# A change to a kernel

A Trainium2 kernel in raw Bass. Each change is traced through the code before it is run; then its result is given, and at the end why.

## The inputs

From the reference program:

~~~python
D_MODEL = 1024
BATCH = 1
SEQ = 256
DEPTH = 2
DEC_BATCH = 1
DEC_SEQ = 1024
PAST_LEN = 128
HEAD_DIM = 64
D_MIX = D_MODEL
D_DIL = 3 * D_MIX // 8
D_NA = D_MIX // 4
D_CONV = D_MIX - D_DIL - D_NA
N_DIL_HEADS = D_DIL // HEAD_DIM
N_NA_HEADS = D_NA // HEAD_DIM
D_IN = 3 * D_MIX
CONV_WIDTH = 3
DIL_BRANCHES = ((128, 1), (512, 4), (2048, 16))
DIL_BLOCK = 128
GRID_W = 64
NA_ROWS = 8
NA_COLS = 16
NA_COL_BLOCK = 16
NA_KEY_COLS = 32
ROPE_THETA = 10000.0
D_FF = -(-8 * D_MODEL // (3 * 256)) * 256
RMS_EPS = 1e-6
kernel_name = 'hybrid_bidir_conv_dilated_natten_encoder'
_drawn_inputs = setup_inputs
def setup_inputs(seed: int = 0) -> dict:
    key = jax.random.key(seed)
    ks = jax.random.split(key, 14)
    nrm = lambda k, shape, scale: jax.random.normal(k, shape, jnp.float32) * scale
    gain = lambda k: 1.0 + 0.05 * jax.random.normal(k, (DEPTH, D_MODEL), jnp.float32)
    return {
        'x_prompt': nrm(ks[0], (BATCH, SEQ, D_MODEL), 1.0),
        'x_sample': nrm(ks[1], (DEC_BATCH, DEC_SEQ, D_MODEL), 1.0),
        'g_pre_mix': gain(ks[2]),
        'w_in': nrm(ks[3], (DEPTH, D_MODEL, D_IN), D_MODEL ** -0.5),
        'conv_w': nrm(ks[4], (DEPTH, CONV_WIDTH, D_CONV), CONV_WIDTH ** -0.5),
        'rpb': nrm(ks[5], (DEPTH, N_NA_HEADS, 2 * NA_ROWS - 1, 2 * NA_COLS - 1), 0.2),
        'w_out': nrm(ks[6], (DEPTH, D_MIX, D_MODEL), D_MIX ** -0.5),
        'g_post_mix': gain(ks[7]),
        'g_pre_ffn': gain(ks[8]),
        'w_gate': nrm(ks[9], (DEPTH, D_MODEL, D_FF), D_MODEL ** -0.5),
        'w_up': nrm(ks[10], (DEPTH, D_MODEL, D_FF), D_MODEL ** -0.5),
        'w_down': nrm(ks[11], (DEPTH, D_FF, D_MODEL), D_FF ** -0.5),
        'g_post_ffn': gain(ks[12]),
    }
def setup_inputs(seed=0):
    import zlib
    import numpy as np
    out = dict(_drawn_inputs(seed))
    spreads = {}
    factors = {}
    for name, (base, spread) in spreads.items():
        noise = np.random.default_rng([zlib.crc32(name.encode()), seed]).standard_normal(out[name].shape)
        drawn = base * np.exp(spread * noise) if base else spread * noise
        out[name] = __import__('jax').numpy.asarray(drawn.astype(out[name].dtype))
    for name, factor in factors.items():
        out[name] = (out[name] * factor).astype(out[name].dtype)
    return out
~~~

## The kernel

This version passes the check below. Parts that the changes do not touch are left out, as marked.

~~~python
from contextlib import ExitStack
import numpy as np
import concourse.bass as bass
from concourse import mybir
F32 = mybir.dt.float32
F32R = mybir.dt.float32r
ALU = mybir.AluOpType
ACT = mybir.ActivationFunctionType
P = 128
DEPTH = 2
D = 1024
KT = D // P
S_SAMPLE, S_PROMPT = 1024, 256
T = S_SAMPLE + S_PROMPT
CHUNKS = ((0, 512), (512, 512), (1024, 256))
NCH = len(CHUNKS)
TILES = T // P
HD = 64
D_DIL, D_NA, D_CONV = 384, 256, 384
# ... lines 20 to 26 left out
SCALE = HD ** -0.5
DIL_UNITS = [(i, h, 0, 8) for i in range(8) for h in range(2)] + \
# ... lines 29 to 37 left out
NA_UNITS = [(i, h) + na_keys(i) for i in range(TILES) for h in range(2)]
def quads(nkt):
    return [(a, min(4, nkt - a)) for a in range(0, nkt, 4)]
N_DQ = sum(len(quads(u[3])) for u in DIL_UNITS)
N_NQ = sum(len(quads(u[3])) for u in NA_UNITS)
NU = len(DIL_UNITS)
ATT = dict(scored=NU, masked=NU, exped=NU, pv=NU, o_tmp=NU, recip=NU, y=NU, yt=TILES, yb=TILES,
# ... lines 45 to 63 stand in the diff
STEPS = ((), (0, 1), (2, 3), (4, 5), (6,), (7,), (8,), ())
ALL_STEPS = tuple(range(KT + 1))
def squares_out():
    order = []
    for c in range(NCH):
# ... lines 69 to 78 left out
        self.sq = {e: n for n, e in enumerate(order)}
# ... lines 80 to 84 left out
SQ_IN = Squares([("x", c, k) for c in range(NCH) for k in range(KT)])
EVENT = {("y", c): 2 * c for c in range(NCH)} | {("x", c): 2 * c + 1 for c in range(NCH)}
EVENT_IN = {("x", c): c for c in range(NCH)}
START = dict.fromkeys(("sq", "part", "sumd", "rooted", "rstd", "xh", "xl"), 0)
# ... lines 89 to 100 left out
    def after(self, section, times=1):
        return self.body(section, times)
    def body(self, section, it):
        new = At.__new__(At)
        new.names = self.names
        new.base = {k: self.base[k] + it * PER[section].get(SAME.get(k, k), 0)
                    if PER[section].get(SAME.get(k, k), 0) else self.base[k] for k in self.names}
        return new
# ... lines 109 to 124 left out
def build(nc, x, w_in, w_out, w_gate, w_up, w_down, gains, conv_w, rpb, tables, small, mixed, out):
    with ExitStack() as ctx:
        at = [SCRATCH]
        def place(name, shape, dt=F32, offset=None):
            size = int(np.prod(shape[1:])) * 4
            if offset is None:
                offset, at[0] = at[0], at[0] + (size + 31) // 32 * 32
            return nc.alloc_sbuf_tensor_at(name, shape, dt, offset=offset)
        XH = place("XH", [P, KT, T], F32R)
        XL = place("XL", [P, KT, T], F32R)
# ... lines 135 to 137 left out
        WH, WL = [], []
        for s in range(4):
            WH.append(place(f"WH{s}", [P, KT, P], F32R))
            WL.append(place(f"WL{s}", [P, KT, P], F32R))
# ... lines 142 to 152 stand in the diff
        OT = place("OT", [P, 2, HD])
        YN = place("YN", [P, 2, P])
        QS = [place(f"QS{h}", [P, T], F32R) for h in range(2)]
        KH = [place(f"KH{h}", [P, T], F32R) for h in range(2)]
        KL = [place(f"KL{h}", [P, T], F32R) for h in range(2)]
        TA = place("TA", [P, T + 4])
        TB = place("TB", [P, T + 4])
# ... lines 160 to 164 left out
        tab = at[0]
# ... lines 166 to 169 left out
        PTH = [place("PTH0", [P, 2, 4, P], F32R, offset=w3),
               place("PTH1", [P, 2, 4, P], F32R, offset=tab - 8192)]
        PTL = [place("PTL0", [P, 2, 4, P], F32R, offset=w3 + 4096),
               place("PTL1", [P, 2, 4, P], F32R, offset=tab - 4096)]
        at[0] = base
# ... lines 175 to 185 left out
        at[0] = past_norms
# ... lines 187 to 195 left out
        PS = ctx.enter_context(nc.psum_tensor("PS", [P, 8, 512], F32))
        def sem(name):
            return ctx.enter_context(nc.semaphore(name))
        s_consts = sem("consts")
        s_xin = sem("xin")
# ... lines 201 to 206 stand in the diff
        s_load0 = sem("load0")
        s_load1 = sem("load1")
        s_load2 = sem("load2")
        s_gained = sem("gained")
        s_hi = sem("hi")
        s_lo = sem("lo")
        s_group = sem("group")
        s_drained = sem("drained")
        s_xh = sem("xh")
        s_xl = sem("xl")
        s_sq = sem("sq")
        s_part = sem("part")
        s_sumd = sem("sumd")
        s_rooted = sem("rooted")
# ... lines 221 to 223 left out
        s_cell = sem("cell")
        s_swap = sem("swap")
        s_stack_hi = sem("stack_hi")
        s_stack_lo = sem("stack_lo")
        s_mask_may = sem("mask_may")
        s_clear_may = sem("clear_may")
        s_vt = sem("vt")
        s_vh = sem("vh")
        s_vl = sem("vl")
        s_scored = sem("scored")
# ... lines 234 to 244 left out
        s_yout = sem("yout")
        s_mload = sem("mload")
        s_mhi = sem("mhi")
        s_mlo = sem("mlo")
# ... lines 249 to 256 left out
        s_convolved = sem("convolved")
        s_cout = sem("cout")
# ... lines 259 to 266 left out
        block = ctx.enter_context(nc.Block())
        @block.sync
        def _(sp):
            sp.dma_start(EYE[:, :], small).then_inc(s_consts, 16)
            for i in range(TILES):
                sp.dma_start(XIN[:, i, :], x[i * P:(i + 1) * P, :]).then_inc(s_xin, 16)
            def load(at, k, matrix, L, col, ring=0):
                slot = (ring + k) % 3
                sp.wait_ge(s_lo, at["lo"] + (k - 2))
                src = wv[matrix][bass.ds(L, 1), :, :, bass.ds(col, P)]
                sp.dma_start(RAW[slot][:, :, :], src.rearrange("l p t n -> (l p) t n")) \
                    .then_inc(loads[slot], 16)
            def load_down(at, k, L, row):
                slot = (1 + k) % 3
                sp.wait_ge(s_lo, at["lo"] + (k - 2))
                sp.dma_start(RAW[slot][:, :, :].rearrange("p t n -> p (t n)"),
                             w_down[bass.ds(L, 1), bass.ds(row, P), :]
# ... lines 284 to 308 stand in the diff
                        for h in range(2):
                            sp.dma_start(
# ... lines 311 to 319 stand in the diff
                        sp.wait_ge(s_cout, 16 * at["cout"])
                    else:
                        sp.wait_ge(s_mlo, at["mlo"] + 8 * c)
# ... lines 323 to 329 stand in the diff
                with sp.Fori(0, 10) as j:
                    b = at.body("ffn", j)
                    for k, (m, f) in enumerate((("up", 0), ("gate", 1), ("up", 1), ("gate", 2))):
                        load(b, k, m, L, j * (2 * P) + f * P, ring=1)
                    for k in range(2):
                        load_down(b, 4 + k, L, j * (2 * P) + k * P)
# ... lines 336 to 342 left out
            for i in range(TILES):
                sp.wait_ge(s_zo, 2 * i + 2)
                sp.dma_start(out[i * P:(i + 1) * P, :], ZO[:, i % 2, :]).then_inc(zouts[i % 2], 16)
            for half in range(2):
# ... lines 347 to 356 stand in the diff
                slot = (ring + k) % 3
                pool.wait_ge(s_hi, at["hi"] + (k + 1))
                nc.gpsimd.tensor_tensor(WL[slot_w][:, :, :], RAW[slot][:, :, :],
                                        WH[slot_w][:, :, :].bitcast(F32), ALU.subtract) \
                    .then_inc(s_lo, 1)
# ... lines 362 to 371 left out
            def join(c, used):
                t0, n = CHUNKS[c]
                for k in range(KT):
                    pool.wait_ge(s_group, used)
                    nc.gpsimd.tensor_tensor(X[:, k, t0:t0 + n],
                                            XL[:, k, t0:t0 + n].bitcast(F32),
# ... lines 378 to 399 stand in the diff
                        nc.gpsimd.tensor_tensor(TB[:, t0:t0 + n], TB[:, t0:t0 + n],
                                                TA[:, o - 1:o - 1 + n], ALU.mult) \
                            .then_inc(s_convolved, 1)
                at.step("dil", 3)
# ... lines 404 to 423 stand in the diff
                        unit_low(8 * c + nb + 3)
                        for k in STEPS[nb] if c else ():
# ... lines 426 to 455 left out
                for k, w in ((0, 1), (1, 0), (2, 1)):
                    gain(at, k, k, 2, ring=1)
                    low(at, k, w, ring=1)
                for c in range(NCH):
# ... lines 460 to 469 stand in the diff
        def _(act):
            def high(at, k, slot_w, free, gained=None, ring=0):
                slot = (ring + k) % 3
                if gained is None:
                    act.wait_ge(loads[slot], 16 * (at["trip"] + ((ring + k) // 3 + 1)))
                else:
                    act.wait_ge(s_gained, at["gained"] + (gained + 1))
                act.wait_ge(s_group, at["group"] + free)
                nc.scalar.activation(WH[slot_w][:, :, :], RAW[slot][:, :, :], ACT.Copy) \
                    .then_inc(s_hi, 1)
            def square(at, order, event, src, kind, c, i):
                n = CHUNKS[c][1]
                if i == 0:
                    if (kind, c - 1) in event:
                        act.wait_ge(s_sumd, at["sumd"] + (event[kind, c - 1] + 1))
                    elif at is not START:
                        act.wait_ge(s_sumd, at["sumd"])
                    dst = SSUM[kind][:, 0:n]
                else:
                    k = order.add[kind, c, i]
                    if k >= 2:
                        act.wait_ge(s_part, at["part"] + (k - 1))
                    elif at is not START:
                        act.wait_ge(s_part, at["part"])
                    dst = SQ[:, k % 2, 0:n]
                nc.scalar.activation(dst, src, ACT.Square).then_inc(s_sq, 1)
# ... lines 496 to 501 left out
            def new_high(at, order, Y, t_y, c, i):
                t0, n = CHUNKS[c]
                act.wait_ge(s_z, at["z"] + 16 * c + 2 * (i + 1))
                nc.scalar.activation(XH[:, i, t0:t0 + n], Y[:, i, t_y:t_y + n], ACT.Copy) \
                    .then_inc(s_xh, 1)
                square(at, order, EVENT, Y[:, i, t_y:t_y + n], "x", c, i)
            act.wait_ge(s_started, 1)
            for c, (t0, n) in enumerate(CHUNKS):
                for i in range(KT):
                    act.wait_ge(s_turned, 8 * c + i + 1)
                    nc.scalar.activation(XH[:, i, t0:t0 + n], PS[:, i % 4, 0:n], ACT.Copy) \
                        .then_inc(s_xh, 1)
                    square(START, SQ_IN, EVENT_IN, PS[:, i % 4, 0:n], "x", c, i)
                root(START, c, n)
            def split_q(b, src_ready):
                src_ready()
                nc.scalar.activation(QS[0][0:64, :], TA[0:64, 0:T], ACT.Copy).then_inc(s_stack_hi, 1)
                nc.scalar.activation(QS[1][64:128, :], TA[64:128, 0:T], ACT.Copy) \
                    .then_inc(s_stack_hi, 1)
            def split_k(b, src_ready):
                src_ready()
                for h in range(2):
                    own = TB[64 * h:64 * h + 64, 0:T]
                    for half in (h, 1 - h):
                        nc.scalar.activation(KH[h][64 * half:64 * half + 64, :], own, ACT.Copy) \
                            .then_inc(s_stack_hi, 1)
            def swap_halves(b, src, group, cell):
                act.wait_ge(s_drained, b["drained"] + group)
                act.wait_ge(s_cell, b["cell"] + cell)
                for q in range(4):
                    o = q ^ 1
                    nc.scalar.activation(TC[32 * o:32 * o + 32, 0:T], src[32 * q:32 * q + 32, 0:T],
                                         ACT.Copy).then_inc(s_swap, 1)
            def split_v(b):
                for g, (bank, a, n) in enumerate(VBANKS):
# ... lines 537 to 543 stand in the diff
                    act.wait_ge(s_masked, b["masked"] + (u + 1))
                    nc.scalar.activation(PR[:, u % 2, 0:nkt * P], PR[:, u % 2, 0:nkt * P], ACT.Exp,
                                         scale=-1.0, bias=NM[:, u % 4:u % 4 + 1],
                                         accum_out=SM[:, u % 4:u % 4 + 1]).then_inc(s_exped, 1)
                def o_low(u):
                    act.wait_ge(s_pv, b["pv"] + (u + 1))
                    act.wait_ge(s_recip, b["recip"] + (u + 1))
                    if u >= 2:
                        act.wait_ge(s_y, b["y"] + (u - 1))
                    nc.scalar.activation(OT[:, u % 2, :], PS[:, banks[u % 2], HD:P],
                                         ACT.Copy, scale=RC[:, u % 4:u % 4 + 1]) \
                        .then_inc(s_o_tmp, 1)
                def y_block(i):
                    act.wait_ge(s_yt, b["yt"] + (i + 1))
                    if i == 0:
                        act.wait_ge(s_yout, 16 * b["yout"])
                    nc.scalar.activation(YB[:, i * P:(i + 1) * P],
                                         PS[:, banks[1], 0:P], ACT.Copy) \
                        .then_inc(s_yb, 1)
                exp(0)
                for u in range(NU + 2):
                    if u < NU:
                        for g, (a, n) in enumerate(quads(units[u][3])):
                            act.wait_ge(s_tp, b["tp"] + (starts[u] + g + 1))
                            if u >= 2:
                                act.wait_ge(s_pv, b["pv"] + (u - 1))
                            nc.scalar.activation(
                                PTH[u % 2][:, g, 0:n, :].rearrange("p t q -> p (t q)"),
                                PS[:, 4 + g, 0:n * P], ACT.Copy).then_inc(s_pth, 1)
                    if u >= 3 and u % 2:
                        y_block(u // 2 - 1)
                    if u + 1 < NU:
# ... lines 576 to 601 stand in the diff
                                  TB[:, 0:T]).then_inc(s_cout, 16)
# ... lines 603 to 620 stand in the diff
                    t0, n = CHUNKS[c]
                    act.wait_ge(s_mload, 16 * (at["mload"] + (c + 1)))
                    act.wait_ge(s_group, at["group"] + 8 * c)
                    for i in range(KT):
# ... lines 625 to 632 stand in the diff
                        square(at, SQ_OUT, EVENT, YO[c % 2][:, nb, 0:n], "y", c, nb)
                        if nb == KT - 1 and c + 1 < NCH:
                            mixed_high(c + 1)
                        unit_high(8 * c + nb + 3)
# ... lines 637 to 711 left out
        def _(dve):
# ... lines 713 to 720 left out
            def rope(b, X, block, factor):
                dve.wait_ge(s_tab, 16 * (b["tab"]))
                dve.wait_ge(s_swap, b["swap"] + 4 * (block + 1))
                dve.wait_ge(s_drained, b["drained"] + 3 * (block + 1))
                for Z, col in ((X, 1920), (TC, 1920 + 1024)):
                    for t0, n in ((0, S_SAMPLE), (S_SAMPLE, S_PROMPT)):
                        nc.vector.scalar_tensor_tensor(Z[:, t0:t0 + n], Z[:, t0:t0 + n], factor,
                                                       TAB[:, col:col + n], ALU.mult, ALU.mult) \
                            .then_inc(s_cell, 1)
# ... lines 730 to 736 stand in the diff
                                        QS[1][64:128, :].bitcast(F32), ALU.subtract) \
                    .then_inc(s_stack_lo, 1)
# ... lines 739 to 745 stand in the diff
                            .then_inc(s_stack_lo, 1)
            def split_v(b):
                for g, (bank, a, n) in enumerate(VBANKS):
                    dve.wait_ge(s_vh, b["vh"] + (g + 1))
                    ps = PS[:, bank, 0:n * P].rearrange("p (t h d) -> p t h d", h=2, d=HD)
# ... lines 751 to 753 left out
            def attention(b, units, banks, table, beside=None):
# ... lines 755 to 776 left out
                for u in range(NU + 1):
                    if beside is not None:
                        beside(u)
                    if u < NU:
                        for g, (a, n) in enumerate(quads(units[u][3])):
                            dve.wait_ge(s_pth, b["pth"] + (starts[u] + g + 1))
                            high = PTH[u % 2][:, g, 0:n, :].rearrange("p t q -> p (t q)")
# ... lines 784 to 795 left out
            def one_over(at, event, dst):
                dve.wait_ge(s_rooted, at["rooted"] + (event + 1))
                nc.vector.reciprocal(dst, RT[:, 0:dst.shape[1]]).then_inc(s_rstd, 1)
            def step(at, Y, t_y, c, k, which):
                t0, n = CHUNKS[c]
                if k == 0:
                    dve.wait_ge(s_rstd, at["rstd"] + (EVENT["y", c] + 1))
# ... lines 803 to 809 stand in the diff
                    nc.vector.tensor_tensor(z, z, X[:, k, t0:t0 + n], ALU.add) \
                        .then_inc(s_z, 1)
                if k:
                    i = k - 1
                    dve.wait_ge(s_xh, at["xh"] + (8 * c + i + 1))
                    nc.vector.tensor_tensor(XL[:, i, t0:t0 + n], Y[:, i, t_y:t_y + n],
# ... lines 816 to 821 stand in the diff
            dve.sem_inc(s_cout, 16)
            for c, (t0, n) in enumerate(CHUNKS):
                for i in range(KT):
                    dve.wait_ge(s_sq, 8 * c + i + 1)
                    nc.vector.tensor_tensor(XL[:, i, t0:t0 + n], PS[:, i % 4, 0:n],
                                            XH[:, i, t0:t0 + n].bitcast(F32), ALU.subtract) \
                        .then_inc(s_xl, 1)
                one_over(START, c, RS[:, t0:t0 + n])
            def dil_table(i, h, nkt):
# ... lines 831 to 838 left out
            with dve.Fori(0, DEPTH) as L:
                at = At(L)
                at.step("layer0")
# ... lines 842 to 861 stand in the diff
                            g = u // 2 - 1
                            t0, n = CHUNKS[g % 3]
                            Z = (TA, TB, TB)[g // 3]
                            if g == 6:
                                dve.wait_ge(s_gated, b["gated"] + 2)
                            scale_out(b, 9 + g, Z[:, t0:t0 + n], t0, n, 7).then_inc(s_drained, 1)
# ... lines 868 to 875 left out
                        if u in (17, 19):
                            tap = {17: 0, 19: 2}[u]
                            dve.wait_ge(s_cell, b["cell"] + (14 if tap == 0 else 15))
                            nc.vector.scalar_tensor_tensor(TA[:, 0:T + 1], TC[:, tap:tap + T + 1],
                                                           CW[:, tap:tap + 1], TA[:, 0:T + 1],
                                                           ALU.mult, ALU.add).then_inc(s_cell, 1)
                    attention(b, DIL_UNITS, DIL_OUT, dil_table, convolution)
# ... lines 883 to 898 stand in the diff
                                            ALU.add).then_inc(s_cell, 1)
                    dve.wait_ge(s_cell, b["cell"] + 1)
                    nc.vector.tensor_copy(IB[:, :, :, :], EB[:, :, 2:12, :]).then_inc(s_cell, 1)
                    dve.wait_ge(s_cell, b["cell"] + 2)
                    nc.vector.memset(IB[0:64, :, 8:10, :], MASKED).then_inc(s_cell, 1)
                    nc.vector.memset(IB[64:128, :, 0:1, :], MASKED).then_inc(s_cell, 1)
# ... lines 905 to 1008 left out
        def _(pe):
# ... lines 1010 to 1013 left out
            def group(at, slot_w, g, bank, c, back=3):
                t0, n = CHUNKS[c]
                pe.wait_ge(s_drained, at["drained"] + (g - back + 1))
                for t in range(KT):
                    last = products(PS[:, bank, 0:n], WH[slot_w][:, t, :],
# ... lines 1019 to 1021 left out
            def project(at, k, slot_w, g, banks, x_from=None):
                pe.wait_ge(s_lo, at["lo"] + (k + 1))
                for c in range(NCH):
                    if x_from is not None:
                        pe.wait_ge(s_xl, x_from + 8 * (c + 1))
                    group(at, slot_w, g + c, banks[c], c)
# ... lines 1028 to 1035 left out
            pe.sem_inc(s_group, 9)
            pe.wait_ge(s_consts, 16)
            pe.wait_ge(s_xin, 16 * TILES)
            for c, (t0, n) in enumerate(CHUNKS):
                for i in range(KT):
                    if 8 * c + i >= 4:
                        pe.wait_ge(s_xl, 8 * c + i - 3)
                    for j in range(n // P):
                        last = nc.tensor.transpose(PS[:, i % 4, j * P:(j + 1) * P],
                                                   XIN[:, t0 // P + j, i * P:(i + 1) * P], ident)
                    last.then_inc(s_turned, 1)
                sum_partitions(START, SQ_IN, EVENT_IN, "x", c)
            def turn_v(b):
                for g, (bank, a, n) in enumerate(VBANKS):
                    for j in range(n):
                        t = a + j
                        last = nc.tensor.transpose(PS[:, bank, j * P:(j + 1) * P],
                                                   TA[:, t * P:(t + 1) * P], ident)
                    last.then_inc(s_vt, 1)
            def attention(b, units, banks, beside=None):
                starts = quad_starts(units)
                def scores(u):
# ... lines 1058 to 1061 left out
                    for a, n in quads(nkt):
# ... lines 1063 to 1065 left out
                        last = nc.tensor.matmul(bank, q, KL[h][:, keys], start=False, stop=True)
                    last.then_inc(s_scored, 1)
                def turn(u):
# ... lines 1069 to 1072 left out
                    for g, (a, n) in enumerate(quads(nkt)):
                        for j in range(n):
                            last = nc.tensor.transpose(
# ... lines 1076 to 1078 left out
                def values(u):
# ... lines 1080 to 1086 left out
                    for g, (a, n) in enumerate(quads(nkt)):
                        pe.wait_ge(s_ptl, b["ptl"] + (starts[u] + g + 1))
                        for j in range(n):
                            v = V[:, k0 + a + j, h, :]
                            nc.tensor.matmul(o, PTH[u % 2][:, g, j, :], v, start=a + j == 0, stop=False)
                            last = nc.tensor.matmul(o, PTL[u % 2][:, g, j, :], v, start=False,
# ... lines 1093 to 1117 left out
            with pe.Fori(0, DEPTH) as L:
                at = At(L)
                at.step("layer0")
# ... lines 1121 to 1127 stand in the diff
                        g = u // 2
                        k, c = divmod(g, 3)
# ... lines 1130 to 1136 stand in the diff
                                            XH[:, t, t0:t0 + n], XL[:, t, t0:t0 + n], t == 0,
                                            t == KT - 1)
                        if u % 2 and part == 1:
                            last.then_inc(s_group, 1)
                    attention(b, DIL_UNITS, DIL_OUT, convolution)
                at.step("dil", 3)
# ... lines 1143 to 1155 stand in the diff
                                pe.wait_ge(s_mlo, at["mlo"] + (8 * c + t + 1))
                            last = products(PS[:, nb % 4, 0:n], WH[u % 3][:, t, :],
                                            WL[u % 3][:, t, :], MH[:, t, 0:n], ML[:, t, 0:n],
                                            t == 0, t == KT - 1)
                        last.then_inc(s_group, 1)
# ... lines 1161 to 1210 left out
            for i in range(TILES):
                for half in range(2):
# ... lines 1213 to 1215 left out
                    for j in range(4):
                        last = nc.tensor.transpose(PS[:, k % 4, j * P:(j + 1) * P],
                                                   ACC[:, 4 * half + j, i * P:(i + 1) * P], ident)
                    last.then_inc(s_zt, 1)
VBANKS = ((4, 0, 4), (5, 4, 4), (7, 8, 2))
DIL_OUT, NA_OUT = (6, 6), (6, 7)
SUM_BANK = 4
CONV_PARTS = ((0, S_SAMPLE, 1), (S_SAMPLE, S_PROMPT, S_SAMPLE + 2))
def quad_starts(units):
    starts = [0]
    for u in units:
        starts.append(starts[-1] + len(quads(u[3])))
    return starts
def kernel(x_prompt, x_sample, g_pre_mix, w_in, conv_w, rpb, w_out, g_post_mix,
# ... lines 1230 to 1234 left out
    gains = np.stack([np.asarray(g) for g in (g_pre_mix, g_post_mix, g_pre_ffn, g_post_ffn)], 1)
    gains = gains.reshape(DEPTH, 4, KT, P).transpose(0, 3, 1, 2).reshape(DEPTH, P, 4 * KT)
# ... lines 1237 to 1252 left out
~~~

## The check

Each version is built for the chip and then run in the instruction-level simulator with its race detector on. The run must end, and the outputs must be finite and agree with the reference within bounds. A version can fail by a data race, a semaphore race, a deadlock, NaN or inf, wrong values, a read of memory that it has not written, or a refusal by the build. The simulator fills memory that was never written with NaN and refuses most reads of bytes that still belong to an earlier tile.

## Change 1, to the kernel above

~~~diff
--- before.py
+++ after.py
@@ -45,19 +45,19 @@
            yout=1, vt=3, vh=3, vl=3, stack_hi=6, stack_lo=6)
 UPDATE = dict(sq=48, part=42, sumd=6, rooted=6, rstd=6, joined=24, z=48, xh=24, xl=24)
 PER = {
-    "layer0": dict(gains=1, tab=1),
+    "layer0": dict(gains=1, gmix=1, tab=1, trip=1, unit=3, gained=3),
     "dil": dict(trip=2, unit=6, gained=6, group=18, tp=N_DQ, pth=N_DQ, ptl=N_DQ, swap=8, cell=16,
                 cw=1, cout=1, gated=2, convolved=2, **ATT),
     "na": dict(trip=1, unit=3, gained=3, group=9, tp=N_NQ, pth=N_NQ, ptl=N_NQ, cell=5, bias_in=4,
                **ATT),
-    "out": dict(trip=8, unit=24, group=24, mload=3, mhi=24, mlo=24, **UPDATE),
+    "out": dict(trip=7, unit=21, group=24, mload=3, mhi=24, mlo=24, **UPDATE),
     "ffn0": dict(unit=1, gained=1, group=3, gate=3, sig=3, sgr=3),
     "ffn": dict(trip=2, unit=6, gained=4, group=36, gate=6, sig=6, sgr=6, h=6, hh=6, hl=6),
     "ffn1": dict(unit=5, gained=3, group=33, gate=3, sig=3, sgr=3, h=6, hh=6, hl=6),
     "upd": dict(trip=2, cleared=1, **UPDATE),
 }
 COUNT = {"layer0": 1, "dil": 3, "na": 2, "out": 1, "ffn0": 1, "ffn": 10, "ffn1": 1, "upd": 1}
-FIRST = dict(group=9, drained=3, lo=3, cell=1, yout=1, cout=1, sq=24, part=21, sumd=3, rooted=3,
+FIRST = dict(group=9, gained=1, drained=3, lo=3, cell=1, yout=1, cout=1, sq=24, part=21, sumd=3, rooted=3,
              rstd=3, xh=24, xl=24)
 SAME = {"hi": "unit", "lo": "unit", "drained": "group"}
 ORDER = list(PER)
@@ -142,11 +142,12 @@
         w3 = at[0] - 8192
         EYE = place("EYE", [P, 2 * P + GRID_W])
         ident, ones, cmask = EYE[:, 0:P], EYE[:, P:2 * P], EYE[:, 2 * P:]
-        GL = place("GL", [P, 4 * KT])
-        CW = place("CW", [P, 3])
+        GP = place("GP", [P, 2 * KT])
+        GL = place("GL", [P, 3 * KT])
         EPSC = place("EPSC", [P, 1])
         base = at[0]
-        STAT = place("STAT", [P, 12])
+        STAT = place("STAT", [P, 16])
+        CW = STAT[:, 12:15]
         NM = STAT[:, 0:4]
         SM = STAT[:, 4:8]
         RC = STAT[:, 8:12]
@@ -201,6 +202,7 @@
         s_turned = sem("turned")
         s_started = sem("started")
         s_gains = sem("gains")
+        s_gmix = sem("gmix")
         s_tab = sem("tab")
         s_bias_in = sem("bias_in")
         s_cw = sem("cw")
@@ -284,25 +286,30 @@
                              .rearrange("l p n -> (l p) n")).then_inc(loads[slot], 16)
             with sp.Fori(0, DEPTH) as L:
                 at = At(L)
+                sp.wait_ge(s_gained, at["gained"])
+                sp.dma_start(GP[:, 0:KT], gains[bass.ds(L, 1), :, 0:KT]
+                             .rearrange("l p n -> (l p) n")).then_inc(s_gmix, 16)
+                for k, part in enumerate((1, 0, 2)):
+                    load(at, k, "in", L, part * D_DIL)
                 sp.wait_ge(s_xl, at["xl"])
-                sp.dma_start(GL[:, :], gains[bass.ds(L, 1), :, :].rearrange("l p n -> (l p) n")) \
+                sp.dma_start(GL[:, :], gains[bass.ds(L, 1), :, KT:].rearrange("l p n -> (l p) n")) \
                     .then_inc(s_gains, 16)
                 sp.dma_start(TAB[:, :], tables).then_inc(s_tab, 16)
                 at.step("layer0")
-                with sp.Fori(0, 3) as j:
-                    b = at.body("dil", j)
-                    for k in range(3):
-                        load(b, k, "in", L, j * P + k * D_DIL)
+                def dil_loads(b, j, following):
+                    for k, part in enumerate((1, 2, 0)):
+                        load(b, k, "in", L, j * P + (3 * D_DIL + 3 * D_NA + part * D_CONV))
                     sp.wait_ge(s_cell, b["cell"])
-                    sp.dma_start(CW[:, :], conv_w[bass.ds(L, 1), bass.ds(j, 1), :, :]
+                    sp.dma_start(CW, conv_w[bass.ds(L, 1), bass.ds(j, 1), :, :]
                                  .rearrange("l c p w -> (l c p) w")).then_inc(s_cw, 16)
-                    for k, part in enumerate((1, 2, 0)):
-                        load(b, 3 + k, "in", L, j * P + (3 * D_DIL + 3 * D_NA + part * D_CONV))
+                    for k, col in enumerate(following):
+                        load(b, 3 + k, "in", L, col)
+                with sp.Fori(0, 2) as j:
+                    dil_loads(at.body("dil", j), j, [j * P + (P + part * D_DIL)
+                                                     for part in (1, 0, 2)])
+                dil_loads(at.body("dil", 2), 2, [3 * D_DIL + part * D_NA for part in (1, 0, 2)])
                 at.step("dil", 3)
-                with sp.Fori(0, 2) as j:
-                    b = at.body("na", j)
-                    for k in range(3):
-                        load(b, k, "in", L, j * P + 3 * D_DIL + k * D_NA)
+                def na_loads(b, j, matrix, following):
                     sp.wait_ge(s_masked, b["masked"])
                     for half in range(2):
                         rows = slice(1, 15) if half == 0 else slice(0, 14)
@@ -311,9 +318,12 @@
                                 EB[64 * half:64 * half + 64, h, :, :],
                                 rpb[bass.ds(L, 1), bass.ds(j * 2 + h, 1), :, rows, :]
                                 .rearrange("l h q r k -> (l h q) r k")).then_inc(s_bias_in, 16)
+                    for k, col in enumerate(following):
+                        load(b, k, matrix, L, col)
+                na_loads(at.body("na", 0), 0, "in", [P + 3 * D_DIL + part * D_NA
+                                                     for part in (1, 0, 2)])
+                na_loads(at.body("na", 1), 1, "out", [k * P for k in range(3)])
                 at.step("na", 2)
-                for k in range(3):
-                    load(at, k, "out", L, k * P)
                 for c, (t0, n) in enumerate(CHUNKS):
                     if c == 0:
                         sp.wait_ge(s_yout, 16 * at["yout"])
@@ -323,7 +333,7 @@
                     sp.dma_start(MS[:, :, 0:n], mixed[:, :, t0:t0 + n].rearrange("b p n -> p b n")) \
                         .then_inc(s_mload, 16)
                     for u in range(8 * c + (3 if c == 0 else 0), 8 * c + 8):
-                        load(at, u, "out", L, u % KT * P)
+                        load(at, u - 3, "out", L, u % KT * P)
                 at.step("out")
                 load(at, 0, "gate", L, 0)
                 at.step("ffn0")
@@ -347,10 +357,12 @@
                 sp.wait_ge(zouts[half], 16 * (TILES // 2))
         @block.gpsimd
         def _(pool):
-            def gain(at, k, g, which, ring=0):
+            def gain(at, k, g, which, ring=0, scale=None):
                 slot = (ring + k) % 3
                 pool.wait_ge(loads[slot], 16 * (at["trip"] + ((ring + k) // 3 + 1)))
-                gcol = GL[:, which * KT:which * KT + KT].unsqueeze(2).to_broadcast([P, KT, P])
+                gcol = GL[:, which * KT - KT:which * KT] if which else GP[:, 0:KT]
+                gcol = gcol if scale is None else scale
+                gcol = gcol.unsqueeze(2).to_broadcast([P, KT, P])
                 nc.gpsimd.tensor_tensor(RAW[slot][:, :, :], RAW[slot][:, :, :], gcol, ALU.mult) \
                     .then_inc(s_gained, 1)
             def low(at, k, slot_w, ring=0):
@@ -378,22 +390,33 @@
                                             XH[:, k, t0:t0 + n].bitcast(F32), ALU.add) \
                         .then_inc(s_joined, 1)
             pool.sem_inc(s_lo, 3)
+            pool.sem_inc(s_gained, 1)
             for kind, c, i in SQ_IN.sq:
                 add_square(START, SQ_IN, EVENT_IN, kind, c, i)
             with pool.Fori(0, DEPTH) as L:
                 at = At(L)
+                pool.wait_ge(s_started, 2)
+                pool.wait_ge(s_gmix, 16 * (at["gmix"] + 1))
+                for k in range(3):
+                    gain(at, k, k, 0)
+                    low(at, k, k)
                 at.step("layer0")
                 with pool.Fori(0, 3) as j:
                     b = at.body("dil", j)
                     pool.wait_ge(s_gains, 16 * b["gains"])
-                    for k in range(6):
+                    for k in range(3):
                         gain(b, k, k, 0)
-                        low(b, k, k % 3)
+                        low(b, k, k)
+                    for k in range(3, 6):
+                        gain(b, k, k, 0)
+                    low(b, 3, 0)
                     for k, (t0, n, o) in enumerate(CONV_PARTS):
                         pool.wait_ge(s_drained, b["drained"] + 15)
                         pool.wait_ge(s_cell, b["cell"] + 13)
                         nc.gpsimd.tensor_tensor(TC[:, o:o + n], TA[:, t0:t0 + n], TB[:, t0:t0 + n],
                                                 ALU.mult).then_inc(s_gated, 1)
+                    low(b, 4, 1)
+                    low(b, 5, 2)
                     for t0, n, o in CONV_PARTS:
                         pool.wait_ge(s_drained, b["drained"] + 18)
                         pool.wait_ge(s_cell, b["cell"] + 16)
@@ -404,20 +427,18 @@
                 with pool.Fori(0, 2) as j:
                     b = at.body("na", j)
                     for k in range(3):
-                        gain(b, k, k, 0)
+                        gain(b, k, k, 0, scale=GP[:, bass.ds(j * KT, KT)])
                         low(b, k, k)
                 at.step("na", 2)
                 ffn = at.after("out")
                 for c in range(NCH):
                     join(c, at["group"])
                 def unit_low(u):
-                    if u < 24:
-                        low(at, u, u % 3)
+                    if 3 <= u < 24:
+                        low(at, u - 3, u % 3)
                     if u == 24:
                         gain(ffn, 0, 0, 2)
                         low(ffn, 0, 0)
-                for u in range(3):
-                    unit_low(u)
                 for c in range(NCH):
                     for nb in range(KT):
                         add_square(at, SQ_OUT, EVENT, "y", c, nb)
@@ -460,10 +481,11 @@
                     scaled_gate(at, c, c)
                 low(at, 3, 2, ring=1)
                 low(at, 4, 3, ring=1)
-                for c in range(NCH):
-                    join(c, at["group"] + 9)
+                used = at["group"] + 9
                 at.step("ffn1")
                 for kind, c, i in SQ_UPD.sq:
+                    if kind == "y" and i == 0:
+                        join(c, used)
                     add_square(at, SQ_UPD, EVENT, kind, c, i)
                 at.step("upd")
         @block.scalar
@@ -537,7 +559,7 @@
                     act.wait_ge(s_vt, b["vt"] + (g + 1))
                     ps = PS[:, bank, 0:n * P].rearrange("p (t h d) -> p t h d", h=2, d=HD)
                     nc.scalar.activation(V[:, a:a + n, :, 0:HD], ps, ACT.Copy).then_inc(s_vh, 1)
-            def attention(b, units, banks):
+            def attention(b, units, banks, beside):
                 starts = quad_starts(units)
                 def exp(u):
                     i, h, k0, nkt = units[u]
@@ -576,26 +598,31 @@
                         exp(u + 1)
                     if 1 <= u <= NU:
                         o_low(u - 1)
+                    beside(u)
             def store_block(b, block):
                 act.wait_ge(s_yb, b["yb"] + TILES)
                 act.dma_start(mixed[bass.ds(block, 1), :, :].rearrange("b p n -> (b p) n"),
                               YB[:, :]).then_inc(s_yout, 16)
             with act.Fori(0, DEPTH) as L:
                 at = At(L)
+                for k in range(3):
+                    high(at, k, k, 3 * k - 6, gained=k)
                 at.step("layer0")
                 with act.Fori(0, 3) as j:
                     b = at.body("dil", j)
-                    for k in range(3):
-                        high(b, k, k, 3 * k - 6, gained=k)
-                    swap_halves(b, TA, 3, 0)
-                    split_q(b, lambda: act.wait_ge(s_cell, b["cell"] + 5))
-                    swap_halves(b, TB, 6, 5)
-                    split_k(b, lambda: act.wait_ge(s_cell, b["cell"] + 10))
-                    high(b, 3, 0, 3, gained=3)
+                    swap_halves(b, TB, 3, 0)
+                    split_k(b, lambda: act.wait_ge(s_cell, b["cell"] + 5))
+                    swap_halves(b, TA, 6, 5)
+                    split_q(b, lambda: act.wait_ge(s_cell, b["cell"] + 10))
+                    high(b, 0, 0, 3, gained=0)
                     split_v(b)
-                    high(b, 4, 1, 6, gained=4)
-                    high(b, 5, 2, 9, gained=5)
-                    attention(b, DIL_UNITS, DIL_OUT)
+                    high(b, 1, 1, 6, gained=1)
+                    high(b, 2, 2, 9, gained=2)
+                    def next_high(u):
+                        for k, when in enumerate((8, 14, 19)):
+                            if u == when:
+                                high(b, 3 + k, k, 12 + 3 * k, gained=3 + k)
+                    attention(b, DIL_UNITS, DIL_OUT, next_high)
                     store_block(b, j)
                     act.wait_ge(s_convolved, b["convolved"] + 2)
                     act.dma_start(mixed[bass.ds(j + 5, 1), :, :].rearrange("b p n -> (b p) n"),
@@ -603,18 +630,19 @@
                 at.step("dil", 3)
                 with act.Fori(0, 2) as j:
                     b = at.body("na", j)
-                    for k in range(3):
-                        high(b, k, k, 3 * k - 6, gained=k)
-                    split_q(b, lambda: act.wait_ge(s_drained, b["drained"] + 3))
-                    split_k(b, lambda: act.wait_ge(s_drained, b["drained"] + 6))
+                    split_k(b, lambda: act.wait_ge(s_drained, b["drained"] + 3))
+                    split_q(b, lambda: act.wait_ge(s_drained, b["drained"] + 6))
                     split_v(b)
-                    attention(b, NA_UNITS, NA_OUT)
+                    def next_high(u):
+                        if u in (2, 5, 8):
+                            high(b, u // 3, u // 3, 9, gained=u // 3)
+                    attention(b, NA_UNITS, NA_OUT, next_high)
                     store_block(b, j + 3)
                 at.step("na", 2)
                 ffn = at.after("out")
                 def unit_high(u):
                     if u < 24:
-                        high(at, u, u % 3, u - 2 if u >= 3 else 3 * u - 6)
+                        high(at, u - 3, u % 3, u - 2)
                     if u == 24:
                         high(ffn, 0, 0, -2, gained=0)
                 def mixed_high(c):
@@ -625,8 +653,6 @@
                         nc.scalar.activation(MH[:, i, 0:n], MS[:, i, 0:n], ACT.Copy) \
                             .then_inc(s_mhi, 1)
                 mixed_high(0)
-                for u in range(3):
-                    unit_high(u)
                 for c, (t0, n) in enumerate(CHUNKS):
                     for nb in range(KT):
                         act.wait_ge(s_drained, at["drained"] + (8 * c + nb + 1))
@@ -730,7 +756,7 @@
                 dve.wait_ge(s_cell, b["cell"] + (5 * block + 4))
                 nc.vector.tensor_tensor(X[:, 0:T], X[:, 0:T], TC[:, 0:T], ALU.add).then_inc(s_cell, 1)
             def split_q(b):
-                dve.wait_ge(s_stack_hi, b["stack_hi"] + 2)
+                dve.wait_ge(s_stack_hi, b["stack_hi"] + 6)
                 nc.vector.tensor_tensor(QS[0][64:128, :], TA[0:64, 0:T], QS[0][0:64, :].bitcast(F32),
                                         ALU.subtract).then_inc(s_stack_lo, 1)
                 nc.vector.tensor_tensor(QS[1][0:64, :], TA[64:128, 0:T],
@@ -739,7 +765,7 @@
             def split_k(b):
                 for h in range(2):
                     own = slice(64 * h, 64 * h + 64)
-                    dve.wait_ge(s_stack_hi, b["stack_hi"] + 4 + 2 * h)
+                    dve.wait_ge(s_stack_hi, b["stack_hi"] + 2 * (h + 1))
                     for half in (h, 1 - h):
                         nc.vector.tensor_tensor(KL[h][64 * half:64 * half + 64, :], TB[own, 0:T],
                                                 KH[h][own, :].bitcast(F32), ALU.subtract) \
@@ -803,7 +829,7 @@
                 if k < KT:
                     z = Y[:, k, t_y:t_y + n]
                     nz = at["z"] + (16 * c + 2 * k)
-                    nc.vector.scalar_tensor_tensor(z, z, GL[:, which * KT + k:which * KT + k + 1],
+                    nc.vector.scalar_tensor_tensor(z, z, GL[:, which * KT - KT + k:which * KT - KT + k + 1],
                                                    RT[:, 0:n], ALU.mult, ALU.mult).then_inc(s_z, 1)
                     dve.wait_ge(s_joined, at["joined"] + (8 * c + k + 1))
                     dve.wait_ge(s_z, nz + 1)
@@ -816,6 +842,7 @@
                                             XH[:, i, t0:t0 + n].bitcast(F32), ALU.subtract) \
                         .then_inc(s_xl, 1)
             nc.vector.memset(EPSC[:, :], EPS).then_inc(s_started, 1)
+            nc.vector.memset(GP[:, KT:], 1.0).then_inc(s_started, 1)
             dve.sem_inc(s_drained, 3)
             dve.sem_inc(s_cell, 1)
             dve.sem_inc(s_yout, 16)
@@ -842,20 +869,20 @@
                 with dve.Fori(0, 3) as j:
                     b = at.body("dil", j)
                     dve.wait_ge(s_rstd, b["rstd"])
-                    for block, (Z, factor) in enumerate(((TA, SCALE), (TB, 1.0), (TA, None))):
+                    for block, (Z, factor) in enumerate(((TB, 1.0), (TA, SCALE), (TA, None))):
                         if block == 0:
-                            dve.wait_ge(s_convolved, b["convolved"])
-                        if block == 1:
                             dve.wait_ge(s_cout, 16 * b["cout"])
+                        if block == 2:
+                            dve.wait_ge(s_stack_lo, b["stack_lo"] + 6)
                         for c, (t0, n) in enumerate(CHUNKS):
                             scale_out(b, 3 * block + c, Z[:, t0:t0 + n], t0, n, c) \
                                 .then_inc(s_drained, 1)
                         if block == 0:
                             rope(b, Z, 0, factor)
-                            split_q(b)
+                            split_k(b)
                         if block == 1:
                             rope(b, Z, 1, factor)
-                            split_k(b)
+                            split_q(b)
                     split_v(b)
                     def convolution(u):
                         if 2 <= u < 20 and u % 2 == 0:
@@ -883,16 +910,18 @@
                 at.step("dil", 3)
                 with dve.Fori(0, 2) as j:
                     b = at.body("na", j)
-                    for block, (Z, factor) in enumerate(((TA, SCALE), (TB, None), (TA, None))):
-                        if block == 1:
+                    for block, (Z, factor) in enumerate(((TB, None), (TA, SCALE), (TA, None))):
+                        if block == 0:
                             dve.wait_ge(s_cout, 16 * b["cout"])
+                        if block == 2:
+                            dve.wait_ge(s_stack_lo, b["stack_lo"] + 6)
                         for c, (t0, n) in enumerate(CHUNKS):
                             scale_out(b, 3 * block + c, Z[:, t0:t0 + n], t0, n, c, factor) \
                                 .then_inc(s_drained, 1)
                         if block == 0:
+                            split_k(b)
+                        if block == 1:
                             split_q(b)
-                        if block == 1:
-                            split_k(b)
                     dve.wait_ge(s_bias_in, 16 * (b["bias_in"] + 4))
                     e3 = EB[:, :, :, :].rearrange("p h r k -> p (h r) k")
                     nc.vector.tensor_tensor(e3, e3, cmask.unsqueeze(1).to_broadcast([P, 28, GRID_W]),
@@ -1121,7 +1150,7 @@
                 with pe.Fori(0, 3) as j:
                     b = at.body("dil", j)
                     for k in range(3):
-                        project(b, k, k, 3 * k, (0, 1, 2), at["xl"] - 24 if k == 0 else None)
+                        project(b, k - 3, k, 3 * k, (0, 1, 2), at["xl"] - 24 if k == 0 else None)
                     def convolution(u, part):
                         if u >= 18:
                             return
@@ -1130,7 +1159,7 @@
                         t0, n = CHUNKS[c]
                         if u % 2 == 0 and part == 0:
                             if c == 0:
-                                pe.wait_ge(s_lo, b["lo"] + (4 + k))
+                                pe.wait_ge(s_lo, b["lo"] + (1 + k))
                             pe.wait_ge(s_drained, b["drained"] + (9 + g))
                         for t in range(4 * (u % 2) + 2 * part, 4 * (u % 2) + 2 * part + 2):
                             last = products(PS[:, 7, 0:n], WH[k][:, t, :], WL[k][:, t, :],
@@ -1143,13 +1172,13 @@
                 with pe.Fori(0, 2) as j:
                     b = at.body("na", j)
                     for k in range(3):
-                        project(b, k, k, 3 * k, (0, 1, 2))
+                        project(b, k - 3, k, 3 * k, (0, 1, 2))
                     attention(b, NA_UNITS, NA_OUT)
                 at.step("na", 2)
                 for c, (t0, n) in enumerate(CHUNKS):
                     for nb in range(KT):
                         u = 8 * c + nb
-                        pe.wait_ge(s_lo, at["lo"] + (u + 1))
+                        pe.wait_ge(s_lo, at["lo"] + (u - 3 + 1))
                         pe.wait_ge(s_drained, at["drained"] + (u - 3 + 1))
                         for t in range(KT):
                             if nb == 0:
~~~

### Trace

1. Hunks in order.
- `PER`/`FIRST`: layer0 gets trip 1, unit 3, gained 3, gmix 1; out falls to trip 7, unit 21; `FIRST` gained=1.
- Placement: new `GP`, `GL` of 3*KT, `CW` moved into `STAT`.
- New semaphore `s_gmix`.
- Sync: the first q/k/v weights of a layer load before the `s_xl` wait; each dil/na body loads the next body's weights; out loads use index u-3.
- Pool: `gain` with `scale`, layer0 gains, moved lows, w_out gained by ones, `join` moved into the update loop.
- Act: k before q, `next_high` beside attention.
- DVE: k block first, new `s_stack_lo` waits, `GL` column shift, `GP` memset.
- PE: lo waits lowered by 3.

2. Space and shapes. Before: GL 128 B, CW padded to 32 B, STAT 48 padded to 64, 224 in all. After: GP 64, GL 96, STAT 64, 224. `base` and every later offset stay. `STAT[:, 12:15]` meets no NM/SM/RC column. `gains[..., KT:]` has 24 columns, which fits GL. The `which` uses become: 1 to columns 0..7, 2 to 8..15, 3 to 16..23. Each shifts by KT with the load.

3. Ring counts. Trips per layer before the ffn: 1 + 3*2 + 2 + 7 = 16, the old 6+2+8. Units: 3+18+6+21 = 48, also the old total. Gained: 3+18+6 = 27 before the ffn, three more than before, for w_out. Layer start, L=1: ffn1 units 2, 3, 4 used RAW slots 0, 1, 2. `load(at, 0)` waits lo-2, so unit 2's low is done; k=1 waits lo-1, k=2 waits lo. Each slot is free.

4. Does `GP` have a writer before each read? Columns 8..15 come from the memset, the second `s_started` increment, and Pool waits for 2. Act still waits 1, met by the EPSC memset, which is earlier on a strict FIFO engine. Columns 0..7 come by DMA, and Pool waits `16 * (at["gmix"] + 1)`, 16 then 32. At L=1 the DMA waits `s_gained >= at["gained"]`, so every earlier gain has read GP. At L=0 that is 1, given by `pool.sem_inc(s_gained, 1)`.

5. Do the columns match the consumers? Layer0 loads parts (1,0,2), that is k, q, v. DVE drains (TB,1.0), (TA,SCALE), (TA,None). dil j=0 loads P+part*D_DIL for j=1; j=1 gives 2P; body 2 loads na block 0; na 0 loads na block 1; na 1 loads w_out columns 0, P, 2P. Pool's scale for na is `GP[:, bass.ds(j * KT, KT)]`: j=0 the gains, j=1 ones. Multiplying by 1.0 leaves w_out intact.

6. dil body, slots and counts. Conv weights are units 0..2; high waits groups 3, 6, 9 after the projections that read WH0..2. PE conv waits lo+1+k. The next units 3..5 wait groups 12, 15, 18, exactly the end of conv k on WH k. `low(b,3,0)` uses RAW 0 and WH0 and waits hi+4. The next body's `project(b, k-3, ...)` waits lo-2, lo-1, lo. Middle trip j=1 starts with six more units, so lo-2 is unit 3 of j=0.

7. Can Pool's new order deadlock? `low(b,3,0)` waits for Act at u=8, which needs group 12, finished by PE at u=5 after DVE drains at u=2 and 4. Then gated is issued, needing drained+15 (DVE u=12). DVE needs gated at u=14, and low 4, which needs Act u=14, sits after gated. Act u=14 needs group 15, PE u=11. `low(b,5,2)` needs Act u=19 and group 18, PE u=17, which waits drained 17, DVE u=16. Convolved follows, and DVE does not wait for it inside attention. No cycle appears.

8. Is RAW safe under the early gains? Load 3 waits lo+1, load 5 waits lo+3, all met by lows 0..2. Gain writes RAW, high waits gained, low waits hi. Sync's `s_cell` wait before loads 3..5 asks only for the previous body's cells. That closes it.

9. TA/TB reuse. The removed DVE convolved wait is replaced by `s_cout` at block 0. Act issues that store after `s_convolved +2`, so full cout covers Pool's reads of TA and TB. TC: the first swap waits cell+0, the second cell+5 after the first rope. Act's stack_hi order is four for k, two for q; DVE waits 2, 4, then 6. V overwrites TA only after DVE waits stack_lo+6, which follows stack_hi+6, so both engines' q reads are over.

10. PE used to be held by lows whose highs Act produced after attention. Does the prefetch expose PSUM? Projections write banks 0..2. PE's last values wait for ptl of unit 19, behind DVE's scores of that unit. `turn_v` writes 4, 5 and 7, and bank 7 holds NA's last transposed y read by Act. The v drain follows stack_lo+6, hence Act's splits, which Act issues after its last `y_block`. The waits inside attention are left out; the drained v that `turn_v` must read orders this through DVE.

11. CW now lies in the overlay region. Its DMA at L=1 comes after `load(b,2)`, which waits for all three layer0 lows. These follow Act's highs, issued after Act's update squares and root. `s_xl` is also met. Earlier users are finished. Between bodies `s_cell` covers the readers.

12. Out. u=3: load index 0, slot 0, lo-2; high waits group+1, so unit 0 has left WH0; low hi+1. u=23: index 20, trip 20//3+1 = 7. u=24 goes to the ffn base, 21 units later. PE waits lo+u-2, so the first three units are the prefetched ones. In na, highs at u=2, 5, 8 use indices 0, 1, 2 and wait group 9, after all projections.

13. `join` in the update: `used` is taken before `at.step("ffn1")`. Join c runs before Pool's adds of y c, and root of y c needs those adds, so it precedes DVE's step on c. Act and DVE rewrite XH/XL of chunk c only after z, which waits for joined. Values and count 24 hold.

14. Early RAW loads at L=0 precede `s_xl`. An overlap of RAW with XIN would be a race; the placement lines are left out, and nothing printed shows one.

15. No fault follows from the printed lines. The riskiest new access is the high/low write of WH0 during dil attention, closed by the `12 + 3 * k` group wait and hi. The forecast is a pass, with the unseen RAW placement as the main doubt.

Verdict before the run: it passes the check (chance of passing: 80 in 100).

### Result

The version failed with a data race.

~~~text
PsumBankConflict: PSUM bank conflict (core 0): PE WRITE(PS) and the earlier DVE READ(PS) both use PSUM bank 0, partitions 0-31, and nothing orders them: the earlier instruction is DVE instruction #25 and engine PE is only synchronized with DVE instructions through #24.
Prior Instruction I-4143 : DVE TensorTensor wait:S[sq]>=21 out=[dt.float32r@XL_50_set+6144:[[10240, 128], [1, 256]]] in=[dt.float32@PS_set:[[4096, 128], [1, 256]], dt.float32@XH_49_set+6144:[[10240, 128], [1, 256]]] op=AluOpType.subtract  update:S[xl]++1
Current Instruction I-6654 :  PE Matmult wait:S[drained]>=R[PE_tmp_6651] out=[dt.float32@PS_set:[[4096, 128], [1, 512]]] in=[dt.float32r@XH_49_set:[[10240, 128], [1, 512]], dt.float32r@WH0_56_set:[[1024, 128], [1, 128]]] start_tensor_calc=True stop_tensor_calc=False tile_size=(128, 128) tile_position=(0, 0) 
~~~

## Trying a fix

The DVE read, waiting for `s_sq` 21, is the opening split of chunk 2, i=4, in bank 0; it is the 21st `s_xl` increment. PE's last opening transpose waits only for 8 * 2 + 7 - 3 = 20. PE's write is a first-layer projection into bank 0: `s_lo` and `s_drained` order no opening read, and `x_from` asks for 8. Bank 1 has the same gap: read 22 against a wait for 16. Before the change, `s_lo` needed gains loaded after Sync's `s_xl` wait. Moving the three loads and lows ahead of it removed that chain. PE must wait for 24 before its loop, which covers banks 0 to 3 and Act's earlier reads through `s_sq`. At L=1, Act issues the highs after waiting for every z, hence after DVE's drains. A PE wait keeps the early loads.

~~~diff
--- before.py
+++ after.py
@@ -1075,4 +1075,5 @@
                     last.then_inc(s_turned, 1)
                 sum_partitions(START, SQ_IN, EVENT_IN, "x", c)
+            pe.wait_ge(s_xl, NCH * KT)
             def turn_v(b):
                 for g, (bank, a, n) in enumerate(VBANKS):
~~~

The wait for 24 orders the last four opening reads before any projection. It cannot block: those splits need only transposes and sums that PE has already issued, and the update's increments come after PE's later work. No count or space changes. What remains is a fault hidden behind this one, above all CW in the overlay region, whose other tenants are not printed, or a prefetch reordering during attention. Chance of passing: 77 in 100.

The patched version passed the check.

The run confirms that `pe.wait_ge(s_xl, NCH * KT)` closes the fault; the patched version was not run on a chip. It cures banks 0 and 1 and keeps the early loads. It orders slightly more than the reported pair needs: the first bank 0 group needs 21 and the first bank 1 group needs 22, not 24. Two phrases are false. "order no opening read": `s_lo` follows Act's highs, queued behind its opening reads. "need only transposes and sums": the splits also need Act's squares and Pool's adds. The L=1 sentence rests on left-out calls of `new_high`.

## Why change 1 failed

The rule is that TensorE may rewrite a PSUM bank, in the 32-partition quadrants that the write touches, only when every other engine's earlier reads there are ordered before the write. A wait on another engine's later work counts only if its chain includes those reads. The moved loads used to inherit that order from `sp.wait_ge(s_xl, at["xl"])`.

The Trainium skill's PSUM page says that a TensorE write and a VectorE read in one bank and quadrant at once raise `PSUM_COLLISION`. Nothing orders this pair on a chip, so harm is possible there, depending on timing.

The trace in hindsight. No step visited the seam between the start phase and layer 0's first projection. Step 10 asked about PSUM, noted "Projections write banks 0..2", and then looked at attention and `turn_v`. It never listed the start's `PS[:, i % 4, 0:n]` readers.

Steps 3, 4 and 14 examined the early loads for slots, `GP` and RAW overlap. None listed what the `s_xl` wait, above which the loads were moved, had ordered through `s_gains`, `s_gained`, `s_hi` and `s_lo`. The diff printed both the move and `at["xl"] - 24 if k == 0 else None`, so the gap could be seen before the run.

Step 15's "No fault follows from the printed lines" is false, since the opening reads and the waits that miss them are printed. Its choice of riskiest access and its forecast of a pass were therefore wrong. Its main doubt, the RAW placement, was not what failed, and the patched version passed with that placement unchanged. The totals in step 3 (16 trips, 48 units, 27 gained) and the group counts in steps 6 and 7 recount correctly.

To carry over. When a load or other work is hoisted above a wait, list everything that wait ordered through the whole chain of the moved work. This includes the previous phase's last PSUM reads in the banks that the first consumer writes.
